# A change to a kernel

A Trainium2 kernel in Tile. Each change is traced through the code before it is run; then its result is given, and at the end why.

## The inputs

From the reference program:

~~~python
D_MODEL = 2048
BATCH = 1
SEQ = 256
DEPTH = 1
MIX_WIDTH = D_MODEL
POOL_WIDTH = MIX_WIDTH // 2
POOL_WINDOWS = (2, 4, 8, 16)
POOL_GROUPS = len(POOL_WINDOWS)
POOL_GROUP_DIM = POOL_WIDTH // POOL_GROUPS
NSA_HEADS = 16
NSA_HEAD_DIM = (MIX_WIDTH - POOL_WIDTH) // NSA_HEADS
NSA_KV_GROUPS = 4
NSA_Q_PER_KV = NSA_HEADS // NSA_KV_GROUPS
KV_WIDTH = NSA_KV_GROUPS * NSA_HEAD_DIM
N_BRANCH = 3
CMP_BLOCK = 32
CMP_STRIDE = 16
CMP_HIDDEN = 256
SEL_BLOCK = 64
N_SEL = 8
WINDOW = 512
Q_BLOCK = 128
FORCE_SCORE = 1e4
IN_SPLITS = (POOL_WIDTH, NSA_HEADS * NSA_HEAD_DIM) + (KV_WIDTH,) * 6 + (NSA_HEADS * N_BRANCH,)
IN_WIDTH = sum(IN_SPLITS)
REL_BUCKETS = 32
REL_MAX_DIST = 128
PEER_HEADS = 8
PEER_N_KEYS = 128
PEER_N_EXPERTS = PEER_N_KEYS * PEER_N_KEYS
PEER_QUERY_DIM = 256
PEER_TOPK = 16
PEER_CHUNK = 128
PLE_DIM = 256
RMS_EPS = 1e-6
NEG_INF = -1e30
kernel_name = 'hybrid_pool_nsa_peer_block'
~~~

The reference program's inputs, by name, type and shape:

~~~text
x: float32 [1, 256, 2048]
p: float32 [1, 1, 256, 256]
rel_bias: float32 [32, 16]
mix_norm_w: float32 [1, 2048]
w_in: float32 [1, 2048, 3632]
q_norm_w: float32 [1, 64]
k_norm_w: float32 [1, 64]
cmp_k_pos: float32 [1, 32, 64]
cmp_k_w1: float32 [1, 2048, 256]
cmp_k_b1: float32 [1, 256]
cmp_k_w2: float32 [1, 256, 64]
cmp_v_pos: float32 [1, 32, 64]
cmp_v_w1: float32 [1, 2048, 256]
cmp_v_b1: float32 [1, 256]
cmp_v_w2: float32 [1, 256, 64]
pool_w: float32 [1, 4, 256, 256]
pool_scale: float32 [1, 1024]
w_out: float32 [1, 2048, 2048]
ffn_norm_w: float32 [1, 2048]
peer_w_q: float32 [1, 2048, 2048]
peer_sub_keys: float32 [1, 8, 2, 128, 128]
peer_u: float32 [1, 16384, 2048]
peer_v: float32 [1, 16384, 2048]
ple_norm_w: float32 [1, 2048]
ple_w_gate: float32 [1, 2048, 2048]
ple_w_proj: float32 [1, 256, 2048]
~~~

## The kernel

This version passes the check below. Parts that the changes do not touch are left out, as marked.

~~~python
from contextlib import ExitStack, nullcontext
import numpy as np
import concourse.bass as bass
import concourse.tile as tile
from concourse import mybir
F32 = mybir.dt.float32
F32R = mybir.dt.float32r
BF = mybir.dt.bfloat16
U32 = mybir.dt.uint32
AF = mybir.ActivationFunctionType
OP = mybir.AluOpType
AX = mybir.AxisListType
PSUM = bass.MemoryType.PSUM
DRAM = bass.MemoryType.DRAM
D, S, NH, NG, DK, NC, NE = 2048, 256, 16, 4, 64, 15, 128
KC = D // 128
EPS = 1e-6
NEG = -1e30
WINDOWS = (2, 4, 8, 16)
PARTS = ((0, 64), (64, 128))
NBIG = 9
RATE = 0.8
CAT = {"a0": 0, "p3": 4, "p2": 6, "p1": 8, "a1": 10, "p0": 14}
SM = {}
# ... lines 25 to 29 left out
SMW = _o
SMH = SM["ident"][0]
CB = {}
# ... lines 33 to 37 left out
CBW = _o
def _buckets():
    rel = np.arange(256)
    f = np.float32
    logr = np.log(np.maximum(rel, 1).astype(f) / f(16)).astype(f)
    large = 16 + (logr / f(np.log(128 / 16)) * f(16)).astype(np.int32)
    return np.where(rel < 16, rel, np.minimum(large, 31))
def body(tc, I, out, dump=None):
    nc = tc.nc
    if dump is None:
        def dump(*a):
            pass
    V, G, A, T = nc.vector, nc.gpsimd, nc.scalar, nc.tensor
    sb = tc.alloc_tile_pool(name="sb", bufs=1)
    dr = tc.alloc_tile_pool(name="dr", bufs=1, space=DRAM)
    ps = tc.alloc_tile_pool(name="ps", bufs=1, space=PSUM)
    pools = {}
    def big(shape, dt, name):
        return sb.tile(shape, dt, name=name, tag="big", bufs=NBIG)
    def a2(shape, name, dt=F32):
        return pools["w"].tile(shape, dt, name=name, tag="a2", bufs=8)
    def a1(shape, name, dt=F32):
        return pools["w"].tile(shape, dt, name=name, tag="a1", bufs=6)
    def small(shape, name, pool):
        return pool.tile(shape, F32, name=name, tag="sml", bufs=3) if pool else a1(shape, name)
    def a0(shape, name, dt=F32):
        return pools["w"].tile(shape, dt, name=name, tag="a0", bufs=12)
    def pm(shape, name="pmm"):
        return ps.tile(shape, F32, name=name, tag="mm", bufs=2)
    def pv(shape, name="pvv"):
        return ps.tile(shape, F32, name=name, tag="v", bufs=4)
    def pg(shape, name="pgg"):
        return ps.tile(shape, F32, name=name, tag="g", bufs=2)
    def mm(o, l, r, start=True, stop=True, skip=False):
        T.matmul(o, l, r, start=start, stop=stop, skip_group_check=skip)
    sma = sb.tile([128, SMH], F32, name="sma")
    nc.sync.dma_start(sma, I["small"][:, 0:SMH])
    smb = sb.tile([128, SMW - SMH], F32, name="smb")
    def smv(n):
        o, w = SM[n]
        return sma[:, o:o + w] if o < SMH else smb[:, o - SMH:o - SMH + w]
    ident = smv("ident")
    ones = smv("ones")
    eps = sb.tile([128, 1], F32, name="eps")
    V.memset(eps, EPS)
    warm = sb.tile([128, 1], F32, name="warm")
    A.activation(warm, eps, AF.Sqrt)
    xT = big([128, KC, S], F32, "xT")
    cb = big([128, CBW], F32, "cb")
    def cbv(n):
        o, w = CB[n]
        return cb[:, o:o + w]
    state = {"n": 0, "acc": 0.0, "lo": (V, V), "main": {}}
    def load(src, cols=1024):
        raw = sb.tile([128, 1024], F32, name="wraw", tag="wraw", bufs=4)
        d = raw[:, :cols]
        if len(src.shape) == 3:
            d = d.rearrange("p (j c) -> p j c", j=src.shape[1])
        nc.sync.dma_start(d, src)
        return raw
    def unit(src, cols=1024):
        return split(load(src, cols), cols)
    def split_half(raw, c0, n):
        hi = sb.tile([128, 512], F32R, name="whi", tag="whi", bufs=4)
        A.activation(hi[:, :n], raw[:, c0:c0 + n], AF.Copy)
        lo = sb.tile([128, 512], F32R, name="wlo", tag="wlo", bufs=4)
        e = state["lo"][state["n"] % len(state["lo"])]
        state["n"] += 1
        i = e.tensor_tensor(lo[:, :n], raw[:, c0:c0 + n], hi.bitcast(F32)[:, :n], op=OP.subtract)
        state["main"][e] = i.ins
        return hi, lo
    def split(raw, cols=1024):
        return [split_half(raw, c0, min(512, cols - c0)) for c0 in range(0, cols, 512)]
    gens = []
    def later(g, first=False):
        gens.insert(0 if first else len(gens), [g, 0])
    def pull():
        for ent in list(gens):
            if ent[1]:
# ... lines 117 to 126 left out
    def drain():
        while gens:
            pull()
    def step(rate):
        state["acc"] += rate
        while state["acc"] >= 1:
            state["acc"] -= 1
            with ExitStack() as st:
                for i in state["main"].values():
                    st.enter_context(tc.issue_after(i))
                pull()
    def gemm(p, src, x, rate=0, units=None, before=None, wide=True):
        for half in range(2):
            u = units and units[half] or unit(src[:, half * 1024:(half + 1) * 1024])
            if callable(u):
                u = u()
            for k in range(8):
                kc = half * 8 + k
                if before and kc in before:
                    before[kc]()
                hi, lo = u[k // 4]
                q = slice((k % 4) * 128, (k % 4) * 128 + 128)
                a, b = hi[:, q], lo[:, q]
                if kc:
                    mm(p[:, 0], b, x[kc, 0], start=False, stop=False, skip=True)
                if wide:
                    mm(p, a, x[kc], start=kc == 0, stop=kc == KC - 1, skip=True)
                else:
                    mm(p[:, 0], a, x[kc, 0], start=kc == 0, stop=False, skip=True)
                    mm(p[:, 0], a, x[kc, 1], start=False, stop=kc == KC - 1, skip=True)
                if kc == 0:
                    mm(p[:, 0], b, x[kc, 0], start=False, stop=False, skip=True)
                step(rate)
    def merge(dst, p, rb, wide=True):
        if not wide:
            return V.tensor_tensor(dst, p[:, 0], rb, op=OP.mult)
        A.copy(dst, p[:, 1])
        V.tensor_tensor(dst, p[:, 0], dst, op=OP.add)
        return V.tensor_tensor(dst, dst, rb, op=OP.mult)
    def rsqrt_v(src, n, name):
        x = a1([128, n], name + "x")
        V.tensor_scalar(x, src, EPS, None, op0=OP.add)
        y = a1([128, n], name + "y")
        yi = y.bitcast(U32)
        V.tensor_scalar(yi, x.bitcast(U32), 1, None, op0=OP.logical_shift_right)
        V.tensor_scalar(yi, yi, -1.0, 1597463007.0, op0=OP.mult, op1=OP.add)
        t = a1([128, n], name + "t")
        for _ in range(3):
            V.tensor_tensor(t, x, y, op=OP.mult)
            V.tensor_tensor(t, t, y, op=OP.mult)
            V.tensor_scalar(t, t, -0.5, 1.5, op0=OP.mult, op1=OP.add)
            V.tensor_tensor(y, y, t, op=OP.mult)
        return y
    class Pair:
        def __init__(self, name):
            self.t = [big([128, KC // 2, 2, S], F32R, name + str(i)) for i in range(2)]
        def __getitem__(self, i):
            if not isinstance(i, tuple):
                return self.t[i // 8][:, i % 8]
            return self.t[i[0] // 8][:, i[0] % 8, i[1]]
        def f32(self, k):
            return self.t[k // 8].bitcast(F32)[:, k % 8, 0]
    def split_x(src, wname, name):
        w = smv(wname)
        x = Pair(name)
        def one(k, pool=False):
            if pool:
                t = a1([128, S], name + "w")
                G.tensor_scalar(x[k, 0], src[:, k], w[:, k:k + 1], None, op0=OP.mult)
                G.tensor_scalar(t, src[:, k], w[:, k:k + 1], None, op0=OP.mult)
                G.tensor_tensor(x[k, 1], t, x.f32(k), op=OP.subtract)
                return
            A.activation(x[k, 0], src[:, k], AF.Copy, scale=w[:, k:k + 1])
            V.scalar_tensor_tensor(x[k, 1], src[:, k], w[:, k:k + 1], x.f32(k), op0=OP.mult, op1=OP.subtract)
        return x, one
    class SumSq:
        def __init__(self, name):
            self.name = name
            self.acc = sb.tile([128, S], F32, name=name + "acc", tag="sqacc", bufs=1)
            self.first = True
        def add(self, x, pool=None, e=G, sq=None):
            if self.first:
                e.tensor_tensor(self.acc, x, x, op=OP.mult)
                self.first = False
                return
            t = small([128, S], self.name + "sq", pool)
            if sq is A:
                A.activation(t, x, AF.Square)
            else:
                (sq or e).tensor_tensor(t, x, x, op=OP.mult)
            e.tensor_tensor(self.acc, self.acc, t, op=OP.add)
        def rstd_front(self, pool=None):
            p = pg([128, S], self.name + "p")
            mm(p, ones, self.acc)
            sq = small([128, S], self.name + "s", pool)
            A.activation(sq, p, AF.Sqrt, bias=eps, scale=1.0)
            r = small([128, S], self.name + "r", pool)
            V.reciprocal(r, sq)
            return p, r
        def rstd_back(self, pr, pool=None):
            p, r = pr
            t = small([128, S], self.name + "t", pool)
            V.scalar_tensor_tensor(t, p, EPS, r, op0=OP.add, op1=OP.mult)
            V.tensor_tensor(t, t, r, op=OP.mult)
            V.tensor_scalar(t, t, -0.5, 1.5, op0=OP.mult, op1=OP.add)
            rb = sb.tile([128, S], F32, name=self.name, tag="rstdB", bufs=1)
            V.tensor_tensor(rb, r, t, op=OP.mult)
            return rb
        def rstd(self, pool=None):
            return self.rstd_back(self.rstd_front(pool), pool)
    pools["w"] = tc.alloc_tile_pool(name="p1", bufs=1)
    pe_order = tc.manual_schedule(engines={mybir.EngineType.PE})
    pe_order.__enter__()
    manual = tc.manual_schedule()
    manual.__enter__()
    def load_x(a, b):
        nc.sync.dma_start(xT[:, a:b], I["xT"][:, a:b])
    def load_w(a, b, raw=None):
        if raw is None:
            raw = sb.tile([128, 1024], F32, name="wraw", tag="wraw", bufs=4)
        o = a // 1024 * 1024
        nc.sync.dma_start(raw[:, a - o:b - o], I["wt"][0][:, a:b])
        return raw
    load_x(0, 2)
    raws = [load_w(0, 512)]
    load_x(2, 4)
    load_w(512, 1024, raws[0])
    load_x(4, 8)
    load_x(8, 12)
    raws.append(load_w(1024, 2048))
    load_x(12, 16)
    raws += [load(I["wt"][1][:, h * 1024:h * 1024 + 1024]) for h in range(2)]
    nc.sync.dma_start(smb, I["small"][:, SMH:])
    nc.sync.dma_start(cb, I["cst"])
    hx, one = split_x(xT, "mixw", "hn")
    s1 = SumSq("rs1")
    w0 = [[], []]
    for k in range(KC):
        one(k, k in (6, 11))
        if k in (0, 2, 7, 8):
            i = (0, 2, 7, 8).index(k)
            w0[i // 2].append(split_half(raws[i // 2], i % 2 * 512, 512))
    bn = big([128, 16, 256], F32, "bn")
    trev = big([128, 16, 256], F32, "trev")
    drt = dr.tile([16, 384], F32, name="drt")
    def bias_rows():
        pb = pg([16, 384], "pb")
        mm(pb, cbv("relb")[:33], cbv("onehot")[:33])
        rt = a2([16, 384], "rt")
        A.copy(rt, pb)
        G.dma_start(drt, rt)
    def bias_load():
        G.dma_start(trev, bass.AP(tensor=drt.tensor, offset=drt.offset, ap=[[1, 128], [384, 16], [1, 256]]))
    def bias_flip():
        for j in range(8):
            p = pg([128, 512], "pflip")
            mm(p, cbv("negj"), trev[:, 2 * j:2 * j + 2, :])
            A.copy(bn[:, 2 * j:2 * j + 2, :].rearrange("p a b -> p (a b)"), p)
            yield
        dump("bn", bn)
    kcf = big([128, 2 * 1024 + 2 * 960], F32, "kcf")
    pk = []
    rs = {}
    def sq1(k0):
        for k in range(k0, k0 + 4):
            s1.add(xT[:, k], sq=(A, V)[k % 2])
    def rs_front():
        rs["p"] = s1.rstd_front()
    def unit_ahead():
        rs["u"] = unit(I["wt"][4][:, 0:1024])
    hooks = [{}, {2: lambda: sq1(0), 10: lambda: sq1(4)},
             {1: bias_rows, 2: lambda: sq1(8), 10: lambda: sq1(12), 12: bias_load},
             {12: unit_ahead, 13: rs_front}]
    for c in range(4):
        pk.append(pv([128, 2, S], "pkv"))
        u = [w0, None, None, None][c]
        if c == 1:
            u = [lambda: split(raws[2]), lambda: split(raws[3])]
        gemm(pk[c], I["wt"][c], hx, 0, u, hooks[c])
    iob = sb.tile([128, 128], BF, name="iob")
    V.tensor_copy(iob, smv("iota"))
    rb1 = s1.rstd_back(rs["p"])
    manual.__exit__(None, None, None)
    def k_evac():
        for c in range(4):
            s_, gp = divmod(c, 2)
            K = kcf[:, s_ * 1024:(s_ + 1) * 1024].rearrange("p (g t) -> p g t", g=4)
            t = a1([128, S], "kt")
            A.copy(t, pk[c][:, 1])
            V.tensor_tensor(t, pk[c][:, 0], t, op=OP.add)
            for gi in range(2):
                for ii in range(2):
                    (V, G)[ii].tensor_tensor(K[ii * 64:ii * 64 + 64, 2 * gp + gi, 0:S - ii],
                                             t[gi * 64:gi * 64 + 64, ii:S], rb1[gi * 64:gi * 64 + 64, ii:S], op=OP.mult)
                yield
    later(k_evac())
    state["lo"] = (V, G)
    later(bias_flip())
    qk = big([128, 4096], F32, "qk")
    qT = qk[:, 0:2048].rearrange("p (c t) -> p c t", c=8)
    kz = qk[:, 2048:4096].rearrange("p (c b i t) -> p c b i t", c=2, b=2, i=2)
    G.memset(qk[:, 2048:4096], 0.0)
    att = big([128, 4096], F32, "att")
# ... lines 330 to 339 left out
    sel2 = cbv("sel2")
    selb = a2([40, 4, 128], "selb", F32R)
    A.copy(selb, cbv("selb")[:40].rearrange("p (c m) -> p c m", c=4))
    qw8 = a0([128, 1], "qw8")
    V.tensor_scalar(qw8, smv("qw"), -(DK ** -0.5), None, op0=OP.mult)
    ready = set()
    def until(name):
        while name not in ready:
            yield 1
    def sumsq(c, sq, ms):
        yield 3
        p = pg([128, 2, 2], "pn")
        for tb in range(2):
            mm(p[:, tb], sq[:, tb * 128:tb * 128 + 128], sel2)
        V.tensor_copy(ms[:, :, 2 * c:2 * c + 2], p)
        yield
# ... lines 356 to 381 left out
    def head_tiles(b, rate):
        ms = a0([128, 2, 8], "ms")
        for c in range(4):
            p = pm([128, 2, S])
            gemm(p, I["wt"][4 + 4 * b + c], hx, rate, (rs["u"], None) if b + c == 0 else None, wide=False)
            dst = kraw[:, c] if b == 0 else qT[:, 4 * (b - 1) + c]
            merge(dst, p, rb1, False)
            sq = a1([128, S], "qsq")
            A.activation(sq, dst, AF.Square)
            later(sumsq(c, sq, ms), True)
        def finish():
            yield 4
            yield from norm(b, ms)
        later(finish(), True)
    head_tiles(0, 0.3)
    def compress():
        for s in range(2):
            K = kcf[:, s * 1024:(s + 1) * 1024].rearrange("p (g t) -> p g t", g=4)
            F = kcf[:, 2048 + s * 960:2048 + (s + 1) * 960].rearrange("p (j g c) -> p j g c", j=16, g=4)
            pos = smv(("posk", "posv")[s])
            for j in range(16):
                G.tensor_tensor(F[:, j], K[:, :, 2 * j:2 * j + 16 * (NC - 1) + 1:16],
                                pos[:, j:j + 1].unsqueeze(2).to_broadcast([128, 4, NC]), op=OP.add)
            yield 6
            ph = [pv([128, 64], "pc1") for _ in range(2)]
            for q in range(4):
                w1 = sb.tile([128, 4, 256], F32, name="w1", tag="wraw", bufs=4)
                nc.sync.dma_start(w1, I["cw1"][s, :, 4 * q:4 * q + 4])
                for j in range(4):
                    for m in range(2):
                        mm(ph[m][:, 0:60], w1[:, j, m * 128:m * 128 + 128],
                           F[:, 4 * q + j].rearrange("p g c -> p (g c)"), start=q == 0 and j == 0, stop=q == 3 and j == 3)
                yield
            hT = a1([128, 2, 60], "chT")
            for m in range(2):
                A.activation(hT[:, m], ph[m][:, 0:60], AF.Gelu, bias=smv("cb1")[:, 2 * s + m:2 * s + m + 1])
            yield 6
            if s == 0:
                w2 = a1([128, 2, 128], "w2d")
                for d in range(2):
                    V.tensor_copy(w2[:, :, d * 64:d * 64 + 64], c1[:, 0:128].rearrange("p (m d) -> p m d", m=2))
                p = pv([128, 64], "pkc")
                for m in range(2):
                    mm(p[:, 0:60], w2[:, m], hT[:, m], start=m == 0, stop=m == 1)
                kc = a1([128, 60], "kc")
                A.copy(kc, p[:, 0:60])
                sq = a1([128, 60], "kcsq")
                V.tensor_tensor(sq, kc, kc, op=OP.mult)
                yield 6
                p = pv([128, 64], "pkn")
                mm(p[:, 0:60], cbv("blk"), sq)
                r = rsqrt_v(p[:, 0:60], 60, "kcn")
                V.scalar_tensor_tensor(kc, kc, smv("kw"), r, op0=OP.mult, op1=OP.mult)
                kv = kc.rearrange("p (g c) -> p g c", g=4)
                for gi in range(2):
# ... lines 437 to 439 left out
            else:
                hx = []
                for m in range(2):
                    t = a2([128, 4, 4, 32], "chx")
                    G.memset(t, 0.0)
                    V.tensor_copy(t[:, :, :, 0:NC],
                                  hT[:, m].rearrange("p (g c) -> p g c", g=4).unsqueeze(2).to_broadcast([128, 4, 4, NC]))
                    hx.append(t)
                yield 6
                p = pv([128, 4, 64], "pvc")
# ... lines 450 to 454 left out
                for r in range(4):
                    rr = slice(r * 32, r * 32 + 32)
                    A.copy(vcz[rr, :, r, :], p[rr])
                yield
        ready.add("cmp")
        dump("kcz", kcz)
        dump("vcz", vcz)
    later(compress())
    rn = a0([128, 2], "rn")
    for tb in range(2):
        p = pv([128, 128], "prn")
        T.transpose(p, rb1[:, tb * 128:tb * 128 + 128], ident)
        V.tensor_copy(rn[:, tb:tb + 1], p[:, 0:1])
    for s, (w, kn, kl) in enumerate(((304, 1, 3), (256, 2, 4))):
        acc = [pm([128, w], "pval") for _ in range(2)]
        k0 = 0
        while k0 < KC:
            if k0 % kl == 0:
                n = min(kl, KC - k0) * w
                raw = load(I["wv%d" % s][:, k0 * w:k0 * w + n], n)
            hi, lo = split_half(raw, k0 % kl * w, kn * w)
            for k in range(kn):
                kc = k0 + k
                a, b = hi[:, k * w:(k + 1) * w], lo[:, k * w:(k + 1) * w]
                for tb in range(2):
                    t = slice(tb * 128, tb * 128 + 128)
                    mm(acc[tb], hx[kc, 0][:, t], a, start=kc == 0, stop=False)
                    mm(acc[tb], hx[kc, 0][:, t], b, start=False, stop=False)
                    mm(acc[tb], hx[kc, 1][:, t], a, start=False, stop=kc == KC - 1)
                step(1.0)
            k0 += kn
        for tb in range(2):
            A.activation(vn[:, s, tb], acc[tb][:, 0:256], AF.Copy, scale=rn[:, tb:tb + 1])
            if s == 0:
                A.activation(gate[:, tb], acc[tb][:, 256:304], AF.Copy, scale=rn[:, tb:tb + 1])
    dump("vn", vn)
    def gates():
        A.activation(gate, gate, AF.Exp, scale=-1.0)
        V.tensor_scalar(gate, gate, 1.0, None, op0=OP.add)
        V.reciprocal(gate, gate)
        dump("gate", gate)
    gv = gate.rearrange("p t (h b) -> p t h b", b=3)
    def qcol(gp, r, qb):
        return qT[:, gp * 4 + r, qb * 128:qb * 128 + 128]
    def coef(sums, qb, h0, n, br):
        rc = a0([128, 16], "rc")
        V.tensor_scalar(rc[:, :n], sums, 1e-30, None, op0=OP.max)
        r2 = a0([128, 16], "rc2")
        V.reciprocal(r2[:, :n], rc[:, :n])
        V.tensor_tensor(r2[:, :n], r2[:, :n], gv[:, qb, h0:h0 + n, br], op=OP.mult)
        return r2
# ... lines 506 to 517 left out
        c0 = 31 if qb else 159
# ... lines 519 to 539 left out
        def cmp_middle():
            ec = box.pop("ec")
            pt = pv([128, 256], "ptc")
            for g in range(2):
                T.transpose(pt[:, g * 128:g * 128 + 128], ec[:, 4 * g:4 * g + 4, :].rearrange("p r c -> p (r c)"), ident)
            yield
            et = a1([128, 256], "etc")
            A.copy(et, pt)
            box["et"] = et
        def cmp_back():
            et, cf = box.pop("et"), box.pop("cf")
            po = pg([128, 8, 64], "poc")
            for g in range(2):
                mm(po[:, 4 * g:4 * g + 4, :], et[:, g * 128:g * 128 + 128], vcz[:, 2 * gp + g])
            yield
            V.tensor_tensor(oa, po, cf[:, 0:8].unsqueeze(2).to_broadcast([128, 8, 64]), op=OP.mult)
# ... lines 556 to 573 left out
        def middle(k):
            e = es.pop(k)
            pt = pv([128, 2, 2, 128], "pt")
            for i in range(2):
                for kb in range(qb + 1):
                    T.transpose(pt[:, i, kb], e[:, i, kb * 128:kb * 128 + 128], ident)
            yield
            et = a2([128, 2, 2, 128], "et")
            A.copy(et[:, :, 0:qb + 1], pt[:, :, 0:qb + 1])
            ets[k] = et
# ... lines 584 to 668 left out
    yx, one = split_x(xT, "ffnw", "x2")
    s2 = SumSq("rs2")
    for m in range(KC):
        p = pm([128, 2, S])
        if m == 0:
            gemm(p, I["wo"][m], cx, RATE, None, {10: drain})
        else:
            gemm(p, I["wo"][m], cx)
        for i in range(2):
            V.tensor_tensor(xT[:, m], p[:, i], xT[:, m], op=OP.add)
        one(m)
        if m:
            s2.add(xT[:, m - 1])
    dump("x1", xT)
    xd = dr.tile([128, KC, S], F32, name="xd")
    nc.scalar.dma_start(xd, xT)
    sk = big([128, 16, 128], F32, "sk")
    nc.scalar.dma_start(sk, I["sk"])
# ... lines 687 to 690 left out
    best = rt_[:, 1024:1280].rearrange("p (t h k) -> p t h k", t=2, h=8)
    posf = rt_[:, 1280:1792].rearrange("p (a t s) -> p a t s", a=2, t=2)
    g_ = rt_[:, 1792:2048].rearrange("p (t s) -> p t s", t=2)
    idx = rt_[:, 2048:2560].rearrange("p (a t s) -> p a t s", a=2, t=2)
    itu = a2([128, 2, 16, 16], "itu", U32)
    posu = a1([128, 2, 8, 16], "posu", U32)
    gT = sb.tile([128, 3, S], BF, name="gT")
    idT = sb.tile([128, 2, S], BF, name="idT")
    qs = {}
    def q_evac(hp):
        q = a1([128, S], "qp")
        merge(q, qs.pop(hp), rb2)
        p = pg([128, 2, 128], "psc")
        for tb in range(2):
            mm(p[:, tb], q[:, tb * 128:tb * 128 + 128], sk[:, hp])
        A.copy(scs[:, hp], p)
    for hp in range(16):
        qs[hp] = pv([128, 2, S], "pq")
        gemm(qs[hp], I["wq"][hp], yx)
        if hp == 0:
            s2.add(xT[:, KC - 1])
        if hp == 1:
            rb2 = s2.rstd()
        if hp >= 3:
            q_evac(hp - 3)
    for hp in range(13, 16):
        q_evac(hp)
    dump("scs", scs)
    def top16(vals, iu, src, w):
        V.max(out=vals[:, 0:8], in_=src)
        V.max_index(out=iu[:, 0:8], in_max=vals[:, 0:8], in_values=src)
        t = a1([128, 256], "tmr")[:, 0:w]
        V.match_replace(out=t, in_to_replace=vals[:, 0:8], in_values=src, imm_value=-3e38)
        V.max(out=vals[:, 8:16], in_=t)
        V.max_index(out=iu[:, 8:16], in_max=vals[:, 8:16], in_values=t)
    def route1(tb, h):
        for i in range(2):
            top16(top[:, tb, 2 * h + i], itu[:, tb, 2 * h + i], scs[:, 2 * h + i, tb], 128)
        c = a1([128, 16, 16], "cand")
        V.tensor_tensor(c, top[:, tb, 2 * h].unsqueeze(2).to_broadcast([128, 16, 16]),
                        top[:, tb, 2 * h + 1].unsqueeze(1).to_broadcast([128, 16, 16]), op=OP.add)
        top16(best[:, tb, h], posu[:, tb, h], c.rearrange("p a b -> p (a b)"), 256)
    def route2(tb):
        bf = best[:, tb]
        d = a1([128, 8, 16], "bd")
        V.tensor_tensor(d, bf, bf[:, :, 0:1].to_broadcast([128, 8, 16]), op=OP.subtract)
        A.activation(d, d, AF.Exp)
        s = a0([128, 8], "bs")
        V.tensor_reduce(s, d, axis=AX.X, op=OP.add)
        r = a0([128, 8], "br")
        V.reciprocal(r, s)
        V.tensor_tensor(g_[:, tb].rearrange("p (h k) -> p h k", h=8), d,
                        r.unsqueeze(2).to_broadcast([128, 8, 16]), op=OP.mult)
        pu = a1([128, 128], "pu", U32)
        pf = posu[:, tb].rearrange("p h k -> p (h k)")
        V.tensor_scalar(pu, pf, 4, None, op0=OP.logical_shift_right)
        V.tensor_copy(posf[:, 0, tb], pu)
        pu = a1([128, 128], "pu", U32)
        V.tensor_scalar(pu, pf, 15, None, op0=OP.bitwise_and)
        V.tensor_copy(posf[:, 1, tb], pu)
        V.tensor_copy(itf[:, tb], itu[:, tb])
    def route3(tb, a, hh):
        w = a2([128, 2, 16, 16], "dec")
        pv_ = posf[:, a, tb].rearrange("p (h s) -> p h s", h=8)
        io = smv("iota")[:, 0:16]
        for h in range(2):
            hd = 2 * hh + h
            V.tensor_tensor(w[:, h], pv_[:, hd].unsqueeze(2).to_broadcast([128, 16, 16]),
                            io.unsqueeze(1).to_broadcast([128, 16, 16]), op=OP.is_equal)
            V.tensor_tensor(w[:, h], w[:, h],
                            itf[:, tb, 2 * hd + a].unsqueeze(1).to_broadcast([128, 16, 16]), op=OP.mult)
        V.tensor_reduce(idx[:, a, tb, hh * 32:hh * 32 + 32], w.rearrange("p h s k -> p (h s) k"), axis=AX.X, op=OP.add)
    def route4(tb):
        t = slice(tb * 128, tb * 128 + 128)
        for a in range(2):
            p = pv([128, 128], "pidx")
            T.transpose(p, idx[:, a, tb], ident)
            V.tensor_copy(idT[:, a, t], p)
        p = pv([128, 128], "pgt")
        T.transpose(p, g_[:, tb], ident)
        V.tensor_copy(gT[:, 0, t], p)
        r1 = a1([128, 128], "gr")
        V.tensor_tensor(r1, p, gT[:, 0, t], op=OP.subtract)
        V.tensor_copy(gT[:, 1, t], r1)
        r2 = a1([128, 128], "gr")
        V.tensor_tensor(r2, r1, gT[:, 1, t], op=OP.subtract)
        V.tensor_copy(gT[:, 2, t], r2)
    tasks = [(route1, (tb, h)) for tb in range(2) for h in range(8)]
    tasks.append((lambda: (route2(0), route2(1)), ()))
    tasks += [(route3, (tb, a, hh)) for tb in range(2) for a in range(2) for hh in range(4)]
    tasks += [(lambda: None, ())] * 6
    tasks += [(route4, (0,)), (route4, (1,))]
    tasks.append((lambda: (dump("idx", idx), dump("g", g_)), ()))
    At = {}
    def u_part(k, todo, first=()):
        lo_, hi_ = PARTS[k]
        n = hi_ - lo_
        total = len(todo)
        for f, arg in first[:1]:
            f(*arg)
        hook = {8: lambda: [f(*arg) for f, arg in first[1:]]}
        for i in range(n):
            i1 = lo_ + i
            if i % 16 == 0:
                At[i1 // 16] = (pax.tile([128, 16, S], F32, name="Ax") if i1 == 112
                                else big([128, 16, S], F32, "A"))
            p = pm([128, 2, S])
            gemm(p, I["ut"][i1], yx, 0, None, hook if i == 0 else None)
            a = At[i1 // 16][:, i1 % 16]
            evac = merge(a, p, rb2)
            A.activation(a, a, AF.Gelu)
            with tc.issue_after(evac.ins) if k == 0 else nullcontext():
                for _ in range((i + 1) * total // n - i * total // n):
                    f, arg = todo.pop(0)
                    f(*arg)
    TB = 4
    gq = {}
    def g_prep(k, t0):
        lo_, hi_ = PARTS[k]
        W = hi_ - lo_
        pe = pools["p"]
        oh2 = pe.tile([128, TB, 128], BF, name="oh2", tag="oh2", bufs=3)
        V.tensor_tensor(oh2, idT[:, 1, t0:t0 + TB].unsqueeze(2).to_broadcast([128, TB, 128]),
                        iob.unsqueeze(1).to_broadcast([128, TB, 128]), op=OP.is_equal)
        e1 = pe.tile([128, TB, W], BF, name="e1", tag="e1", bufs=3)
        V.tensor_tensor(e1, idT[:, 0, t0:t0 + TB].unsqueeze(2).to_broadcast([128, TB, W]),
                        iob[:, lo_:hi_].unsqueeze(1).to_broadcast([128, TB, W]), op=OP.is_equal)
        e3 = pe.tile([128, 3, TB, W], BF, name="e3", tag="e3", bufs=3)
        G.tensor_tensor(e3, e1.unsqueeze(1).to_broadcast([128, 3, TB, W]),
                        gT[:, :, t0:t0 + TB].unsqueeze(3).to_broadcast([128, 3, TB, W]), op=OP.mult)
        gq[t0] = oh2, e3
    def g_mul(k, t0):
        lo_, hi_ = PARTS[k]
        W = hi_ - lo_
        oh2, e3 = gq.pop(t0)
        p = pg([128, TB, W], "pG")
        for t in range(TB):
            for q in range(3):
                mm(p[:, t], oh2[:, t], e3[:, q, t], start=q == 0, stop=q == 2)
        pt = p.rearrange("p t i -> p i t")
        for c in range(W // 16):
            a = At[lo_ // 16 + c][:, :, t0:t0 + TB]
            V.tensor_tensor(a, pt[:, c * 16:c * 16 + 16], a, op=OP.mult)
    idle = [(lambda: None, ())]
    def g_tasks(k):
        def step(i):
            if i < S // TB:
                g_prep(k, i * TB)
            if i >= 2:
                g_mul(k, (i - 2) * TB)
        return [(step, (i,)) for i in range(S // TB + 2)]
    def v_part(k, todo, acc_x, ahl, ahead=None):
        lo_, hi_ = PARTS[k]
        n = 2 * (hi_ - lo_)
        total, done = len(todo), 0
        late = []
        def evac(dq, c, p):
            x = acc_x[:, dq * 4 + c]
            for i in range(2):
                V.tensor_tensor(x, p[:, i], x, op=OP.add)
        for dq in range(4):
            kinds = ((pv, pv, pv, pv), (pm, pm, pv, pv), (pv, pv, pm, pm))[(4 * k + dq) % 3]
            acc = [f([128, 2, S], "pV") for f in kinds]
            for i1 in range(lo_, hi_, 2):
                u = split(load(I["v"][i1 * 128:(i1 + 2) * 128, dq * 512:dq * 512 + 512]
                               .rearrange("(j p) d -> p j d", j=2)))
                if ahead and dq == 3 and i1 == hi_ - 2:
                    ahead()
                a = At[i1 // 16][:, i1 % 16:i1 % 16 + 2]
                pair = ah0 if i1 == lo_ and not dq and k == 0 else ahl[:, i1 // 2 % 4]
                state["ah"] = A.activation(pair[:, :, 0], a, AF.Copy).ins
                V.tensor_tensor(pair[:, :, 1], a, pair[:, :, 0].bitcast(F32), op=OP.subtract)
                first, last = i1 == lo_, i1 == hi_ - 2
                for j in range(2):
                    for c in range(4):
                        q = slice(c * 128, c * 128 + 128)
                        w, x = u[j][0][:, q], u[j][1][:, q]
                        f, l = first and j == 0, last and j == 1
                        if not f:
                            mm(acc[c][:, 0], x, pair[:, j, 0], start=False, stop=False, skip=True)
                        mm(acc[c], w, pair[:, j], start=f, stop=l, skip=True)
                        if f:
                            mm(acc[c][:, 0], x, pair[:, j, 0], start=False, stop=False, skip=True)
                if late:
                    f, arg = late.pop(0)
                    f(*arg)
                done += 1
                for _ in range(done * total // n - (done - 1) * total // n):
                    f, arg = todo.pop(0)
                    f(*arg)
            late = [(evac, (dq, c, acc[c])) for c in range(4)]
            while late and (dq == 3 or len(late) > 2):
                f, arg = late.pop(0)
                f(*arg)
    state["lo"] = (V, G, G)
    u_part(0, tasks)
    state["lo"] = (V, G)
    pools["w"].release()
    pax = tc.alloc_tile_pool(name="pax", bufs=1)
    pools["p"] = tc.alloc_tile_pool(name="pe", bufs=1)
    g0 = g_tasks(0)
    u_part(1, g0[2:-2] + [(lambda: [f(*arg) for f, arg in g0[-2:]], ())] + idle, g0[:2])
    x2 = big([128, KC, S], F32, "x2")
    ahl = big([128, 4, 2, 2, S], F32R, "ahl")
    ah0 = sb.tile([128, 2, 2, S], F32R, name="ah0", tag="wraw", bufs=4)
    todo = g_tasks(1) + idle * 2
    def load_x2(q):
        with tc.issue_after(state["ah"]):
            nc.scalar.dma_start(x2[:, 4 * q:4 * q + 4], xd[:, 4 * q:4 * q + 4])
    for q in range(4):
        todo.insert(8 + 18 * q, (load_x2, (q,)))
    v_part(0, todo, x2, ahl)
    pools["p"].release()
    pools["p"] = tc.alloc_tile_pool(name="pf", bufs=1)
    zx, one = split_x(x2, "plew", "x3")
    s3 = SumSq("rs3")
    def x3(m):
        with tc.issue_after(state["main"][V]):
            one(m)
    pj = big([128, KC, S], F32, "pj")
    ptr = big([128, 2, 2, S], F32R, "ptr")
    pth, ptl = ptr[:, 0], ptr[:, 1]
    pu = []
    def p_ahead():
        pt = load(I["pT"], 512)[:, 0:512].rearrange("p (c t) -> p c t", c=2)
        A.activation(pth, pt, AF.Copy)
        V.tensor_tensor(ptl, pt, ptr.bitcast(F32)[:, 0], op=OP.subtract)
        pu.append(unit(I["pj"][0]))
    todo = idle * 34
    for m in range(12):
        todo += idle * 2 * (m % 4 == 0)
        todo += [(x3, (m,))] + idle * 2 + [(s3.add, (x2[:, m], pools["p"]))] + idle * 3 + idle * (m % 4 == 3) * 6
    v_part(1, todo + idle * (128 - len(todo)), x2, ahl, p_ahead)
    dump("x2", x2)
    for j in range(4):
        u = pu[0] if j == 0 else unit(I["pj"][j])
        for i in range(4):
            p = pv([128, S], "pproj")
            q = slice(i * 128, i * 128 + 128)
            for c in range(2):
                mm(p, u[c][0][:, q], pth[:, c], start=c == 0, stop=False)
                mm(p, u[c][0][:, q], ptl[:, c], start=False, stop=False)
                mm(p, u[c][1][:, q], pth[:, c], start=False, stop=c == 1)
            A.copy(pj[:, 4 * j + i], p)
        one(12 + j)
        s3.add(x2[:, 12 + j], pools["p"], V)
    gs = {}
    def g_evac(m, n=1):
        s = pools["p"].tile([128, S], F32, name="sg", tag="sg", bufs=3)
        p = gs.pop(m)
        for i in range(n):
            t = slice(i * S // n, (i + 1) * S // n)
            merge(s[:, t], p[:, :, t], rb3[:, t], m < KC - 1)
            A.activation(s[:, t], s[:, t], AF.Sigmoid)
            V.tensor_tensor(s[:, t], s[:, t], pj[:, m, t], op=OP.mult)
            V.tensor_tensor(x2[:, m, t], x2[:, m, t], s[:, t], op=OP.add)
            nc.sync.dma_start(out[:, m, t], x2[:, m, t])
    done = 0
    for m in range(KC):
        gs[m] = pv([128, 2, S], "pgate")
        gemm(gs[m], I["wg"][m], zx, wide=m < KC - 1)
        if m == 0:
            rb3 = s3.rstd(pools["p"])
        while done <= m - 2 or (done < m and m >= 6):
            g_evac(done)
            done += 1
    g_evac(KC - 1, 2)
    pools["p"].release()
    pax.release()
    pool_order.__exit__(None, None, None)
    pe_order.__exit__(None, None, None)
    dr.release()
    ps.release()
    sb.release()
def layout(i):
    c = np.ascontiguousarray
    f = np.float32
    o = {}
    def kx(w):
        return w.reshape(-1, 128, w.shape[-1]).transpose(1, 0, 2)
    def cols(w, n):
        d = w.shape[0]
        return c(w.reshape(d // 128, 128, n, 128).transpose(2, 1, 0, 3)).reshape(n, 128, -1)
# ... lines 974 to 995 left out
    def put(t, d, n, v):
        a, wd = d[n]
        v = v.reshape(v.shape[0], -1)
        assert v.shape[1] == wd, (n, v.shape)
        t[:v.shape[0], a:a + wd] = v
# ... lines 1001 to 1008 left out
    put(sm, SM, "iota", np.tile(np.arange(128, dtype=f), (128, 1)))
# ... lines 1010 to 1017 left out
    put(cb, CB, "inv", np.tile(np.stack([1.0 / np.minimum(np.arange(16) + 1, w) for w in WINDOWS]).astype(f)[None],
# ... lines 1019 to 1036 left out
def kernel(**inputs):
# ... lines 1038 to 1041 left out
    aps = {k: nc.dram_tensor("in_%s_dram" % k, v.shape, mybir.dt.from_np(v.dtype), kind="ExternalInput").ap()
           for k, v in arrays.items()}
    out = nc.dram_tensor("out_0_dram", (128, KC, S), F32, kind="ExternalOutput").ap()
# ... lines 1045 to 1050 left out
~~~

## The check

Each version is built for the chip and then run in the instruction-level simulator with its race detector on. The run must end, and the outputs must be finite and agree with the reference within bounds. A version can fail by a data race, a semaphore race, a deadlock, NaN or inf, wrong values, a read of memory that it has not written, or a refusal by the build. The simulator fills memory that was never written with NaN and refuses most reads of bytes that still belong to an earlier tile. Tile gives a tile its slot at its first write; tiles of one tag take their slots in the order in which the code first writes them, while other ready work may be reordered; a deadlock over slots is found when the kernel is built.

## Change 1, to the kernel above

~~~diff
--- before.py
+++ after.py
@@ -55,7 +55,7 @@
     def big(shape, dt, name):
         return sb.tile(shape, dt, name=name, tag="big", bufs=NBIG)
     def a2(shape, name, dt=F32):
-        return pools["w"].tile(shape, dt, name=name, tag="a2", bufs=8)
+        return pools["w"].tile(shape, dt, name=name, tag="a2", bufs=7)
     def a1(shape, name, dt=F32):
         return pools["w"].tile(shape, dt, name=name, tag="a1", bufs=6)
     def small(shape, name, pool):
@@ -87,9 +87,9 @@
     def cbv(n):
         o, w = CB[n]
         return cb[:, o:o + w]
-    state = {"n": 0, "acc": 0.0, "lo": (V, V), "main": {}}
+    state = {"acc": 0.0, "main": {}}
     def load(src, cols=1024):
-        raw = sb.tile([128, 1024], F32, name="wraw", tag="wraw", bufs=4)
+        raw = sb.tile([128, 1024], F32, name="wraw", tag="wraw", bufs=3)
         d = raw[:, :cols]
         if len(src.shape) == 3:
             d = d.rearrange("p (j c) -> p j c", j=src.shape[1])
@@ -97,17 +97,18 @@
         return raw
     def unit(src, cols=1024):
         return split(load(src, cols), cols)
-    def split_half(raw, c0, n):
-        hi = sb.tile([128, 512], F32R, name="whi", tag="whi", bufs=4)
-        A.activation(hi[:, :n], raw[:, c0:c0 + n], AF.Copy)
-        lo = sb.tile([128, 512], F32R, name="wlo", tag="wlo", bufs=4)
-        e = state["lo"][state["n"] % len(state["lo"])]
-        state["n"] += 1
-        i = e.tensor_tensor(lo[:, :n], raw[:, c0:c0 + n], hi.bitcast(F32)[:, :n], op=OP.subtract)
-        state["main"][e] = i.ins
+    def split_tiles():
+        return [sb.tile([128, 1024], F32R, name=n, tag=n, bufs=3) for n in ("whi", "wlo")]
+    def split_part(raw, c0, n, tiles=None):
+        hi, lo = tiles or split_tiles()
+        q = slice(c0, c0 + n)
+        A.activation(hi[:, q], raw[:, q], AF.Copy)
+        i = V.tensor_tensor(lo[:, q], raw[:, q], hi.bitcast(F32)[:, q], op=OP.subtract)
+        state["main"][V] = i.ins
         return hi, lo
     def split(raw, cols=1024):
-        return [split_half(raw, c0, min(512, cols - c0)) for c0 in range(0, cols, 512)]
+        hi, lo = split_part(raw, 0, cols)
+        return [(hi[:, c0:c0 + 512], lo[:, c0:c0 + 512]) for c0 in range(0, cols, 512)]
     gens = []
     def later(g, first=False):
         gens.insert(0 if first else len(gens), [g, 0])
@@ -200,9 +201,9 @@
             V.scalar_tensor_tensor(x[k, 1], src[:, k], w[:, k:k + 1], x.f32(k), op0=OP.mult, op1=OP.subtract)
         return x, one
     class SumSq:
-        def __init__(self, name):
+        def __init__(self, name, key="w"):
             self.name = name
-            self.acc = sb.tile([128, S], F32, name=name + "acc", tag="sqacc", bufs=1)
+            self.acc = pools[key].tile([128, S], F32, name=name + "acc", tag="sqacc", bufs=1)
             self.first = True
         def add(self, x, pool=None, e=G, sq=None):
             if self.first:
@@ -243,7 +244,7 @@
         nc.sync.dma_start(xT[:, a:b], I["xT"][:, a:b])
     def load_w(a, b, raw=None):
         if raw is None:
-            raw = sb.tile([128, 1024], F32, name="wraw", tag="wraw", bufs=4)
+            raw = sb.tile([128, 1024], F32, name="wraw", tag="wraw", bufs=3)
         o = a // 1024 * 1024
         nc.sync.dma_start(raw[:, a - o:b - o], I["wt"][0][:, a:b])
         return raw
@@ -255,7 +256,7 @@
     load_x(8, 12)
     raws.append(load_w(1024, 2048))
     load_x(12, 16)
-    raws += [load(I["wt"][1][:, h * 1024:h * 1024 + 1024]) for h in range(2)]
+    raws.append(load(I["wt"][1][:, 0:1024]))
     nc.sync.dma_start(smb, I["small"][:, SMH:])
     nc.sync.dma_start(cb, I["cst"])
     hx, one = split_x(xT, "mixw", "hn")
@@ -265,7 +266,12 @@
         one(k, k in (6, 11))
         if k in (0, 2, 7, 8):
             i = (0, 2, 7, 8).index(k)
-            w0[i // 2].append(split_half(raws[i // 2], i % 2 * 512, 512))
+            if i % 2 == 0:
+                wt0 = split_tiles()
+            split_part(raws[i // 2], i % 2 * 512, 512, wt0)
+            if i == 1:
+                raws.append(load(I["wt"][1][:, 1024:2048]))
+            w0[i // 2].append([t[:, i % 2 * 512:i % 2 * 512 + 512] for t in wt0])
     bn = big([128, 16, 256], F32, "bn")
     trev = big([128, 16, 256], F32, "trev")
     drt = dr.tile([16, 384], F32, name="drt")
@@ -320,7 +326,6 @@
                                              t[gi * 64:gi * 64 + 64, ii:S], rb1[gi * 64:gi * 64 + 64, ii:S], op=OP.mult)
                 yield
     later(k_evac())
-    state["lo"] = (V, G)
     later(bias_flip())
     qk = big([128, 4096], F32, "qk")
     qT = qk[:, 0:2048].rearrange("p (c t) -> p c t", c=8)
@@ -405,7 +410,7 @@
             yield 6
             ph = [pv([128, 64], "pc1") for _ in range(2)]
             for q in range(4):
-                w1 = sb.tile([128, 4, 256], F32, name="w1", tag="wraw", bufs=4)
+                w1 = sb.tile([128, 4, 256], F32, name="w1", tag="wraw", bufs=3)
                 nc.sync.dma_start(w1, I["cw1"][s, :, 4 * q:4 * q + 4])
                 for j in range(4):
                     for m in range(2):
@@ -465,15 +470,15 @@
         p = pv([128, 128], "prn")
         T.transpose(p, rb1[:, tb * 128:tb * 128 + 128], ident)
         V.tensor_copy(rn[:, tb:tb + 1], p[:, 0:1])
-    for s, (w, kn, kl) in enumerate(((304, 1, 3), (256, 2, 4))):
+    for s, (w, kn, kl) in enumerate(((304, 3, 3), (256, 4, 4))):
         acc = [pm([128, w], "pval") for _ in range(2)]
         k0 = 0
         while k0 < KC:
             if k0 % kl == 0:
                 n = min(kl, KC - k0) * w
                 raw = load(I["wv%d" % s][:, k0 * w:k0 * w + n], n)
-            hi, lo = split_half(raw, k0 % kl * w, kn * w)
-            for k in range(kn):
+            hi, lo = split_part(raw, 0, n)
+            for k in range(n // w):
                 kc = k0 + k
                 a, b = hi[:, k * w:(k + 1) * w], lo[:, k * w:(k + 1) * w]
                 for tb in range(2):
@@ -694,7 +699,7 @@
     idx = rt_[:, 2048:2560].rearrange("p (a t s) -> p a t s", a=2, t=2)
     itu = a2([128, 2, 16, 16], "itu", U32)
     posu = a1([128, 2, 8, 16], "posu", U32)
-    gT = sb.tile([128, 3, S], BF, name="gT")
+    gT = sb.tile([128, S], F32, name="gT")
     idT = sb.tile([128, 2, S], BF, name="idT")
     qs = {}
     def q_evac(hp):
@@ -704,6 +709,13 @@
         for tb in range(2):
             mm(p[:, tb], q[:, tb * 128:tb * 128 + 128], sk[:, hp])
         A.copy(scs[:, hp], p)
+    yn = Pair("xn")
+    fw = smv("ffnw")
+    def norm_x(k):
+        t = a1([128, S], "xnt")
+        V.scalar_tensor_tensor(t, xT[:, k], fw[:, k:k + 1], rb2, op0=OP.mult, op1=OP.mult)
+        A.activation(yn[k, 0], t, AF.Copy)
+        V.tensor_tensor(yn[k, 1], t, yn.f32(k), op=OP.subtract)
     for hp in range(16):
         qs[hp] = pv([128, 2, S], "pq")
         gemm(qs[hp], I["wq"][hp], yx)
@@ -713,6 +725,9 @@
             rb2 = s2.rstd()
         if hp >= 3:
             q_evac(hp - 3)
+        if hp >= 4:
+            for k in range((hp - 4) * 16 // 12, (hp - 3) * 16 // 12):
+                norm_x(k)
     for hp in range(13, 16):
         q_evac(hp)
     dump("scs", scs)
@@ -768,13 +783,7 @@
             V.tensor_copy(idT[:, a, t], p)
         p = pv([128, 128], "pgt")
         T.transpose(p, g_[:, tb], ident)
-        V.tensor_copy(gT[:, 0, t], p)
-        r1 = a1([128, 128], "gr")
-        V.tensor_tensor(r1, p, gT[:, 0, t], op=OP.subtract)
-        V.tensor_copy(gT[:, 1, t], r1)
-        r2 = a1([128, 128], "gr")
-        V.tensor_tensor(r2, r1, gT[:, 1, t], op=OP.subtract)
-        V.tensor_copy(gT[:, 2, t], r2)
+        V.tensor_copy(gT[:, t], p)
     tasks = [(route1, (tb, h)) for tb in range(2) for h in range(8)]
     tasks.append((lambda: (route2(0), route2(1)), ()))
     tasks += [(route3, (tb, a, hh)) for tb in range(2) for a in range(2) for hh in range(4)]
@@ -795,50 +804,49 @@
                 At[i1 // 16] = (pax.tile([128, 16, S], F32, name="Ax") if i1 == 112
                                 else big([128, 16, S], F32, "A"))
             p = pm([128, 2, S])
-            gemm(p, I["ut"][i1], yx, 0, None, hook if i == 0 else None)
+            gemm(p, I["ut"][i1], yn, 0, None, hook if i == 0 else None)
             a = At[i1 // 16][:, i1 % 16]
-            evac = merge(a, p, rb2)
+            A.copy(a, p[:, 1])
+            evac = V.tensor_tensor(a, p[:, 0], a, op=OP.add)
             A.activation(a, a, AF.Gelu)
             with tc.issue_after(evac.ins) if k == 0 else nullcontext():
                 for _ in range((i + 1) * total // n - i * total // n):
                     f, arg = todo.pop(0)
                     f(*arg)
-    TB = 4
+    TB = 8
     gq = {}
     def g_prep(k, t0):
         lo_, hi_ = PARTS[k]
         W = hi_ - lo_
         pe = pools["p"]
-        oh2 = pe.tile([128, TB, 128], BF, name="oh2", tag="oh2", bufs=3)
+        oh2 = pe.tile([128, TB, 128], F32, name="oh2", tag="oh2", bufs=1)
         V.tensor_tensor(oh2, idT[:, 1, t0:t0 + TB].unsqueeze(2).to_broadcast([128, TB, 128]),
                         iob.unsqueeze(1).to_broadcast([128, TB, 128]), op=OP.is_equal)
-        e1 = pe.tile([128, TB, W], BF, name="e1", tag="e1", bufs=3)
+        e1 = pe.tile([128, TB, W], F32, name="e1", tag="e1", bufs=1)
         V.tensor_tensor(e1, idT[:, 0, t0:t0 + TB].unsqueeze(2).to_broadcast([128, TB, W]),
                         iob[:, lo_:hi_].unsqueeze(1).to_broadcast([128, TB, W]), op=OP.is_equal)
-        e3 = pe.tile([128, 3, TB, W], BF, name="e3", tag="e3", bufs=3)
-        G.tensor_tensor(e3, e1.unsqueeze(1).to_broadcast([128, 3, TB, W]),
-                        gT[:, :, t0:t0 + TB].unsqueeze(3).to_broadcast([128, 3, TB, W]), op=OP.mult)
-        gq[t0] = oh2, e3
+        V.tensor_tensor(e1, e1, gT[:, t0:t0 + TB].unsqueeze(2).to_broadcast([128, TB, W]), op=OP.mult)
+        gq[t0] = oh2, e1
     def g_mul(k, t0):
         lo_, hi_ = PARTS[k]
         W = hi_ - lo_
-        oh2, e3 = gq.pop(t0)
+        oh2, e1 = gq.pop(t0)
         p = pg([128, TB, W], "pG")
         for t in range(TB):
-            for q in range(3):
-                mm(p[:, t], oh2[:, t], e3[:, q, t], start=q == 0, stop=q == 2)
+            mm(p[:, t], oh2[:, t], e1[:, t])
         pt = p.rearrange("p t i -> p i t")
         for c in range(W // 16):
             a = At[lo_ // 16 + c][:, :, t0:t0 + TB]
             V.tensor_tensor(a, pt[:, c * 16:c * 16 + 16], a, op=OP.mult)
     idle = [(lambda: None, ())]
     def g_tasks(k):
-        def step(i):
-            if i < S // TB:
-                g_prep(k, i * TB)
-            if i >= 2:
-                g_mul(k, (i - 2) * TB)
-        return [(step, (i,)) for i in range(S // TB + 2)]
+        n = S // TB
+        out_ = [(g_prep, (k, 0))]
+        for i in range(n):
+            if i + 1 < n:
+                out_.append((g_prep, (k, (i + 1) * TB)))
+            out_.append((g_mul, (k, i * TB)))
+        return out_
     def v_part(k, todo, acc_x, ahl, ahead=None):
         lo_, hi_ = PARTS[k]
         n = 2 * (hi_ - lo_)
@@ -882,17 +890,15 @@
             while late and (dq == 3 or len(late) > 2):
                 f, arg = late.pop(0)
                 f(*arg)
-    state["lo"] = (V, G, G)
     u_part(0, tasks)
-    state["lo"] = (V, G)
     pools["w"].release()
     pax = tc.alloc_tile_pool(name="pax", bufs=1)
     pools["p"] = tc.alloc_tile_pool(name="pe", bufs=1)
     g0 = g_tasks(0)
-    u_part(1, g0[2:-2] + [(lambda: [f(*arg) for f, arg in g0[-2:]], ())] + idle, g0[:2])
+    u_part(1, g0[2:] + idle, g0[:2])
     x2 = big([128, KC, S], F32, "x2")
     ahl = big([128, 4, 2, 2, S], F32R, "ahl")
-    ah0 = sb.tile([128, 2, 2, S], F32R, name="ah0", tag="wraw", bufs=4)
+    ah0 = sb.tile([128, 2, 2, S], F32R, name="ah0", tag="wraw", bufs=3)
     todo = g_tasks(1) + idle * 2
     def load_x2(q):
         with tc.issue_after(state["ah"]):
@@ -903,7 +909,7 @@
     pools["p"].release()
     pools["p"] = tc.alloc_tile_pool(name="pf", bufs=1)
     zx, one = split_x(x2, "plew", "x3")
-    s3 = SumSq("rs3")
+    s3 = SumSq("rs3", "p")
     def x3(m):
         with tc.issue_after(state["main"][V]):
             one(m)
@@ -936,7 +942,7 @@
         s3.add(x2[:, 12 + j], pools["p"], V)
     gs = {}
     def g_evac(m, n=1):
-        s = pools["p"].tile([128, S], F32, name="sg", tag="sg", bufs=3)
+        s = pools["p"].tile([128, S], F32, name="sg", tag="sg", bufs=2)
         p = gs.pop(m)
         for i in range(n):
             t = slice(i * S // n, (i + 1) * S // n)
~~~

### Trace

1. The hunks, in order.
 - Tag "a2" goes from 8 slots to 7.
 - `state` loses "n" and "lo". Tag "wraw" goes from 4 slots to 3, for `load`, `load_w`, `w1` and `ah0`.
 - `split_half` becomes `split_part` over [128, 1024] F32R tiles; tags "whi" and "wlo" have 3 slots each, and the subtraction is always on `V`.
 - `SumSq.acc` moves from `sb` to `pools[key]`.
 - The fourth preload is issued inside the `one(k)` loop.
 - The value loop splits a whole load at once.
 - `gT` becomes [128, S] F32. A new pair `yn` takes two "big" tiles; `norm_x` fills it.
 - `u_part` multiplies by `yn` and no longer by `rb2`.
 - `TB` is 8; `oh2` and `e1` are F32 with one slot each; `e3` is gone; `g_tasks` has a new order.
 - `s3` takes key "p"; tag "sg" has 2 slots.

2. The "a2" tiles `dec`, `et` and `chx` are 2048 bytes. Printed holders are `selb`, `rt`, two `chx`, `et`, `itu` and `dec`. In the routing code the overlap is small: `itu` plus successive `dec` tiles, each ended by its `tensor_reduce`. Inside attention, `es.pop(k)` and `ets[k] = et` show a pipeline whose depth is in left-out lines (front, attention). Its depth cannot be counted, so this stays an open risk and not a finding.

3. Preloads. `raws` holds wt0 h0, wt0 h1, wt1 h0: three "wraw" slots. At k=0 and k=2, `split_part(raws[0], 0 / 512, 512, wt0)` reads both halves of `raws[0]`; only then comes `raws.append(load(I["wt"][1][:, 1024:2048]))`. Can the fourth DMA wait on something behind it? It needs the four split instructions, which need `raws[0]` and xT columns whose DMAs precede it on sync. `raws[3]` is then wt1 h1, the index that `split(raws[3])` uses. This closes.

4. "whi"/"wlo" slots. `wt0` is created at i=0 and i=2, so slots 1 and 2 hold c=0; c=1 h0 takes slot 3; c=1 h1 needs slot 1, whose readers are the c=0 h0 matmuls, earlier in PE order. The A and V queues have nothing before that split that needs a later matmul. `unit_ahead` at kc=12 of c=3 adds one unit beside the current one: two live, three slots. `p_ahead` likewise gives the current `u` plus `pu`. Each half of `wt0` is written before its gemm: `w0` entries are slices [0:512] and [512:1024], used by `u[k // 4]`.

5. `state["main"][V] = i.ins` is set before `step` or `x3` uses it. No remaining line reads `state["lo"]`: both later assignments are removed too.

6. Value loop. s=0: k0 = 0, 3, ..., 15; n = 912 for five trips, then min(3, 1)*304 = 304, and `range(n // w)` is 1, so kc=15 carries the stop. s=1: n = 1024, four trips of four. The columns `hi[:, k * w:(k + 1) * w]` end at 912 or 1024, inside the tile and inside what `split_part(raw, 0, n)` wrote.

7. `w1` in the compress generator shares "wraw" with three slots. Every earlier raw tile has its A and V readers ahead in the code, and each `w1` is read by matmuls written directly after it. No raw tile waits on a later `w1`. `ah0` is 2*2*256*4 = 4096 bytes, its slot's size; its first write follows the first `v` load, leaving two slots.

8. `SumSq`. `s1` and `s2` share tag "sqacc" in "p1"; `s1.acc` is last read by `rstd_front` long before `s2`. `s3` is made after `pools["p"]` is "pf", which outlives `s3.rstd`.

9. `yn` coverage. For hp = 4: range(0, 1); hp = 9: 5*16//12 = 6 to 8; hp = 15: 14 to 16. All 16 chunks are written before `u_part`. `rb2` is defined at hp 1. `xT` is no longer changed there, and the DMA to `xd` only reads it. Since `rb2` is inside `yn`, `A.copy(a, p[:, 1])` and the add give the same pre-Gelu value that `merge` gave. The lo part is `t` minus the rounded hi.

10. "big" slots, nine. In the q loop: xT, yx (2), sk, scs, rt_ at most, plus yn (2): eight, taking rt_ and scs as one each (their allocation is left out). In `u_part(0)`: yn 2, scs, rt_, four A. In `u_part(1)`, with i1 = 112 in `pax`, seven A and yn make nine; scs and rt_ end with the routing tasks. yx held the same two places there before. Then x2 and ahl take yn's slots.

11. One slot for `oh2` and `e1`: the order is prep(0), prep(1), mul(0), prep(2), mul(1). Prep(1) first writes `oh2` while mul(0), written later, still has to read the earlier tile. Is this a deadlock? The write waits for the release of tile 0, which needs the eight matmuls of mul(0). PE keeps code order, and before them stand only gemms of i = 0 and 1. Those need V splits and merges, which do not depend on prep(1). The printed `manual` block ended at `manual.__exit__`, so V is free to run them first, provided the left-out `pool_order` does not hold V. mul(0)'s V multiplies read PSUM only and do not need prep(1). The wait resolves; only overlap is lost.

12. `pG` is [128, 8, 64] F32 = 2048 bytes, one bank. Each `mm(p[:, t], oh2[:, t], e1[:, t])` starts and stops; the Trainium skill's PSUM page says that a first matmul clears bits and not data, so the earlier t columns survive. `e1` is written by the comparison, then scaled in place by `gT`, before the matmul. Both operands are F32, as in `mm(p, ones, self.acc)`.

13. Task counts: 1 + 31 + 32 = 64. `u_part(1)` gets 62 + 1 = 63 over 64 trips, all popped; `first` carries prep 0 and 1. In `v_part(0)`: 66 + 4 = 70 over 128; loads at indices 8, 26, 44, 62 run by trips of about 17, 50, 83 and 116, each before its dq group ends at 32, 64, 96, 128.

14. Space. `sb` changes by -4096 (wraw) + 8192 (hi, lo) - 512 (gT) - 1024 (sqacc) = +2560. The former peak over it was pax 16384 + pe 9216 = 25600. Now pax + pe is 16384 + 6144 = 22528, with +2560 giving 25088. With pf: 3072 + 2048 + 1024 = 6144, also 25088. "p1", if its "a2" slots are 2048 bytes like the largest printed tiles: 14336 + 6144 + 1024 + 2560 = 24064 plus twelve "a0" slots; the printed ones of 64 bytes add 768, giving 24832. On these figures all are below 25600, though larger unseen "a2" or "a0" tiles could alter the last.

15. Weighing. The riskiest visible access is prep(i+1) on a single `oh2` slot; step 11 closes it by mul(i)'s independence from it. The depth of "a2" in the left-out attention lines is the remaining doubt, and it would show as a slot deadlock. The forecast is a pass.

Verdict before the run: it passes the check (chance of passing: 77 in 100).

### Result

The version passed the check. It also gave the right result on a Trainium2 chip.

## Why change 1 passed

A near version deadlocked:

~~~text
DeadlockException: Deadlock detected!
Tile wraw_91 (needed by I-92, InstDMACopy from kernel.py::96) is waiting for a slot of tag 'wraw' (without tag= or offset=, a tile's tag is its name) of pool 'sb' (bufs=3); all of that tag's slots are held by wraw_80, wraw_86, wraw_89.
If the tiles on a line above must be live at the same time, raise bufs= for their tag or give some of them another tag.
  line 1049, in kernel: with tile.TileContext(nc) as tc:
~~~

From that version to this one:

~~~diff
--- before.py
+++ after.py
@@ -257,5 +257,5 @@
     raws.append(load_w(1024, 2048))
     load_x(12, 16)
-    raws += [load(I["wt"][1][:, h * 1024:h * 1024 + 1024]) for h in range(2)]
+    raws.append(load(I["wt"][1][:, 0:1024]))
     nc.sync.dma_start(smb, I["small"][:, SMH:])
     nc.sync.dma_start(cb, I["cst"])
@@ -270,4 +270,6 @@
                 wt0 = split_tiles()
             split_part(raws[i // 2], i % 2 * 512, 512, wt0)
+            if i == 1:
+                raws.append(load(I["wt"][1][:, 1024:2048]))
             w0[i // 2].append([t[:, i % 2 * 512:i % 2 * 512 + 512] for t in wt0])
     bn = big([128, 16, 256], F32, "bn")
~~~

The fragile place is the fourth preload. Tag "wraw" now has three slots. Before the splits, `load_w(0, 512)`, `load_w(1024, 2048)` and `load(I["wt"][1][:, 0:1024])` take all three; `load_w(512, 1024, raws[0])` fills the first tile's other half.

In the near version a list comprehension asked for a fourth tile there. The message says that I-92, an `InstDMACopy`, needs wraw_91 while wraw_80, wraw_86 and wraw_89 hold every slot. By their order these are likely the three preloads.

A slot returns only after its tile's readers, here the splits of `raws[0]`, written later. The code stands inside `manual = tc.manual_schedule()`, so the DMA likely could not be passed over; the message names no second waiter.

The passing version appends the tile under `if i == 1:`, after `split_part` has read both halves of `raws[0]`. Those splits need only tiles loaded earlier, and the DMA of `cb`, whose "big" slot comes in code order before that of `hn` in `one(0)`, now also stands before the fourth load on sync, so the slot can be freed, and `split(raws[3])` still finds its tile.

The deciding rule, from the message and the code: a tile's first write needs a free slot of its tag, and under a fixed engine order what frees that slot must not depend on anything that stands behind the write. In the kernel before the change, four slots protected the same early load. The near version was refused while building, so nothing of it reached a chip; this version ran correctly on one.

The trace in hindsight. The forecast was right. Step 3 decided it: it counted three held slots and placed the fourth load after both splits of `raws[0]`, which is the order the near version lacked. It did not mention that the block is manually scheduled.

Two details proved false, without effect on the outcome. Step 5 says that "both later assignments" of `state["lo"]` are removed, but the diff removes three. Step 11 says that mul(0)'s V multiplies "read PSUM only", but they also read `a`, a slice of the SBUF tiles in `At`; they still do not need prep(1).

Steps 2, 10, 11 and 14 leaned on left-out lines: the attention depth over "a2", the allocation of `scs` and `rt_`, the reach of `pool_order`, and the "a2" and "a0" sizes. The pass settles that seven "a2" slots, nine "big" slots, single `oh2` and `e1` slots and the space all suffice.

To carry over. When a change lowers a tag's slot count, count the tiles first written before the first one's last reader in code order, above all inside a manually scheduled block, and check that any further tile is requested only after that reader, or that the reader depends neither on that request nor on anything held behind it.
